# A change to a kernel

A Trainium2 kernel in Tile. Each change is traced through the code before it is run; then its result is given, and at the end why.

## The inputs

From the reference program:

~~~python
D_MODEL = 1024
BATCH = 1
SEQ = 1024
DEPTH = 1
EPS = 1e-6
GMLP_WIDTH = 768
GMLP_GROUPS = 4
GMLP_GROUP_DIM = GMLP_WIDTH // GMLP_GROUPS
GMLP_CHUNK = 128
HEAD_DIM = 64
HEADS_PER_GROUP = 4
DILATED_GROUPS = ((128, 1), (512, 4), (2048, 16))
N_ATTN_GROUPS = 3
N_ATTN_HEADS = N_ATTN_GROUPS * HEADS_PER_GROUP
ATTN_WIDTH = N_ATTN_HEADS * HEAD_DIM
ATTN_OUT_WIDTH = HEADS_PER_GROUP * HEAD_DIM
ATTN_BLOCK = 128
ROPE_THETA = 500000.0
ROT_DIM = HEAD_DIM // 4
N_BRANCHES = 2
IN_WIDTH = 2 * GMLP_WIDTH + 3 * ATTN_WIDTH + N_BRANCHES * D_MODEL
D_FF = 2816
CONV_WIDTH = 3
kernel_name = "hybrid_gmlp_dilated_attn_convffn"
_drawn_inputs = setup_inputs
def setup_inputs(seed: int = 0) -> dict:
    key = jax.random.key(seed)
    ks = jax.random.split(key, 16)
    f32 = jnp.float32
    nrm = lambda k, shape, scale: jax.random.normal(k, shape, f32) * scale
    return {
        "x": nrm(ks[0], (BATCH, SEQ, D_MODEL), 1.0),
        "positions": jnp.broadcast_to(jnp.arange(SEQ, dtype=jnp.int32), (BATCH, SEQ)),
        "mix_norm_g": 1.0 + nrm(ks[1], (DEPTH, D_MODEL), 0.02),
        "w_in": nrm(ks[2], (DEPTH, D_MODEL, IN_WIDTH), D_MODEL ** -0.5),
        "gmlp_norm_g": 1.0 + nrm(ks[3], (DEPTH, GMLP_WIDTH), 0.02),
        "w_spatial": nrm(ks[4], (DEPTH, GMLP_GROUPS, GMLP_CHUNK, GMLP_CHUNK), GMLP_CHUNK ** -0.5),
        "b_spatial": 1.0 + nrm(ks[5], (DEPTH, GMLP_GROUPS, GMLP_CHUNK), 0.1),
        "w_branch_a": nrm(ks[6], (DEPTH, GMLP_WIDTH, D_MODEL), GMLP_WIDTH ** -0.5),
        "w_branch_b": nrm(ks[7], (DEPTH, ATTN_OUT_WIDTH, D_MODEL), ATTN_OUT_WIDTH ** -0.5),
        "w_out": nrm(ks[8], (DEPTH, D_MODEL, D_MODEL), D_MODEL ** -0.5),
        "ffn_norm_g": 1.0 + nrm(ks[9], (DEPTH, D_MODEL), 0.02),
        "w_up": nrm(ks[10], (DEPTH, D_MODEL, 2 * D_FF), D_MODEL ** -0.5),
        "conv_w": nrm(ks[11], (DEPTH, CONV_WIDTH, D_FF), CONV_WIDTH ** -0.5),
        "conv_b": nrm(ks[12], (DEPTH, D_FF), 0.01),
        "w_down": nrm(ks[13], (DEPTH, D_FF, D_MODEL), D_FF ** -0.5),
        "final_norm_g": 1.0 + nrm(ks[14], (D_MODEL,), 0.02),
    }
def setup_inputs(seed=0):
    import zlib
    import numpy as np
    out = dict(_drawn_inputs(seed))
    spreads = {}
    factors = {'mix_norm_g': 4.562,
     'gmlp_norm_g': 8.0,
     'ffn_norm_g': 11.238,
     'conv_b': 31.624,
     'final_norm_g': 8.244}
    for name, (base, spread) in spreads.items():
        noise = np.random.default_rng([zlib.crc32(name.encode()), seed]).standard_normal(out[name].shape)
        drawn = base * np.exp(spread * noise) if base else spread * noise
        out[name] = __import__('jax').numpy.asarray(drawn.astype(out[name].dtype))
    for name, factor in factors.items():
        out[name] = (out[name] * factor).astype(out[name].dtype)
    return out
~~~

## The kernel

This version passes the check below. Parts that the changes do not touch are left out, as marked.

~~~python
from contextlib import ExitStack
from fractions import Fraction
import numpy as np
import concourse.bass as bass
import concourse.tile as tile
from concourse import mybir
from concourse._compat import with_exitstack
from concourse.masks import make_identity
F32 = mybir.dt.float32
F32R = mybir.dt.float32r
BF16 = mybir.dt.bfloat16
I32 = mybir.dt.int32
# ... lines 13 to 21 left out
HALF = 512
# ... lines 23 to 27 left out
NFF = DFF // P
# ... lines 29 to 37 left out
def inv_two_pi_parts(n):
# ... lines 39 to 43 left out
    for i in range(n):
        unit = Fraction(1, 2 ** (14 + 12 * i))
        c = (rest / unit).__floor__()
        parts.append(float(c * unit))
        rest -= c * unit
    return parts
def input_pairs():
# ... lines 51 to 55 left out
    for p in range(3):
        pairs.append(("zv", p))
# ... lines 58 to 65 left out
    for dt in (0, 1, 2, 3, "zu", 4, 5, 6, 7):
        if dt == "zu":
            for p in range(3):
                pairs.append(("zu", p))
                cols += run(OFF_U + 256 * p, 256)
        else:
            pairs.append(("ga", dt))
# ... lines 73 to 93 left out
):
# ... lines 95 to 118 left out
    QK = KT // 2
    NK = NFF // 2
# ... lines 121 to 134 left out
    def to_parts(hi, lo, src, lo_eng):
        nc.scalar.activation(hi, src, AF.Copy)
        fn = lambda: lo_eng.tensor_tensor(lo, src, f32(hi), ALU.subtract)
        if written[0] and lo_eng is nc.vector:
            waiting.append(fn)
        else:
            fn()
    def low(n):
        for _ in range(min(n, len(waiting))):
            waiting.pop(0)()
    def write_order():
        stack = ExitStack()
        stack.enter_context(
            tc.manual_schedule(engines={mybir.EngineType.DVE, mybir.EngineType.Activation})
        )
        written[0] = True
        return stack
    def end_order(stack):
        low(len(waiting))
        written[0] = False
        stack.close()
    def rms_scale(name, src, width, junk):
# ... lines 157 to 159 left out
        nc.gpsimd.tensor_scalar(me, ms, 1.0 / width, EPS, ALU.mult, ALU.add)
# ... lines 161 to 163 left out
    def load_broadcast(dst, src):
        nc.sync.dma_start(dst, src.partition_broadcast(P).rearrange("q o d -> q (o d)"))
    clock = [0]
    pending = {}
    def after(lag, fn):
        pending.setdefault(clock[0] + lag, []).append(fn)
    def tick():
        clock[0] += 1
        for fn in pending.pop(clock[0], []):
            fn()
    def drain():
        while pending:
# ... lines 176 to 179 left out
    def left_parts(rows_of, name, src, part):
        arena, row = rows_of[name]
        for kt in range(QK):
            t = left[name, kt] = two(arena, row + kt)
            c = part * HALF + kt * P
            hi, lo = (t[:, a].rearrange("p (b t) -> p b t", b=4) for a in range(2))
            to_parts(hi, lo, src[:, :, c : c + P], nc.vector)
    PAIRS, _ = input_pairs()
    NP_IN = len(PAIRS)
# ... lines 189 to 192 left out
    cxp = cx_stack.enter_context(tc.tile_pool(name="cxp", bufs=1))
# ... lines 194 to 198 left out
    C = [cpool.tile([P, 2, 1024], F32, name=f"C{i}") for i in range(2)]
    C.append(cxp.tile([P, 2, 1024], F32, name="C2"))
# ... lines 201 to 211 left out
    def weight_sums(st_a, st_v, t3s, key, name, t3_tile, sum_eng):
        if name == "P6":
            b11, b12, b22 = (flat(x) for x in (st_a[:, :QK], st_v[:, :QK], st_v[:, QK:]))
            t3s[key] = t3_tile()
            sum_eng.tensor_tensor(t3s[key], b22, b12, ALU.subtract)
            nc.vector.tensor_tensor(b12, b12, b11, ALU.subtract)
            nc.vector.tensor_tensor(b11, b22, b12, ALU.subtract)
        elif name == "P4":
            b21, t2 = flat(st_a[:, QK:]), flat(st_a[:, :QK])
            sum_eng.tensor_tensor(b21, b21, t2, ALU.subtract)
    def weight_src(st_a, st_v, t3s, key, name):
        if name == "P7":
            return t3s.pop(key).rearrange("p (k c) -> p k c", k=QK)
        st = st_a if name in ("P1", "P2", "P6", "P4") else st_v
        return st[:, QK:] if name in ("P2", "P4", "P3") else st[:, :QK]
# ... lines 227 to 233 stand in the diff
            raws[n, 0], raws.get((n, 1)), in_t3, n, name,
            lambda: wt.tile([P, HALF], F32, name=f"wt3_{n}", tag="t3", bufs=1), nc.vector,
        )
    def in_split(n, name):
        i = counts["in_op"]
        counts["in_op"] += 1
        op = G1[:, 4 + i % OPS_IN, :].rearrange("p (a k c) -> p a k c", a=2, k=QK)
        src = weight_src(raws[n, 0], raws.get((n, 1)), in_t3, n, name)
        in_ops[n, name] = op
        return (
            lambda: nc.scalar.activation(op[:, 0], src, AF.Copy),
            lambda: nc.vector.tensor_tensor(op[:, 1], src, f32(op[:, 0]), ALU.subtract),
        )
    def in_op(n, name):
        if (n, name) not in summed:
# ... lines 249 to 255 stand in the diff
    in_order += [(FIRST + 1, name) for name in ("P2", "P6", "P7", "P5", "P4", "P3")]
    for n in range(FIRST + 2, NP_IN):
        in_order += [(n, name) for name in ("P1", "P6", "P2", "P7", "P5", "P4", "P3")]
    in_ready = {"load": 0, "op": 0}
    def in_ahead(i, far, look):
        while in_ready["load"] < min(i + far, len(in_order)):
            n, name = in_order[in_ready["load"]]
            if name == "P1" or name == "P6":
                in_load(n, int(name == "P6"))
            in_ready["load"] += 1
        while in_ready["op"] < min(i + look, len(in_order)):
# ... lines 267 to 273 stand in the diff
    def x_half(kt, h):
        return X[:, kt, h * HALF : (h + 1) * HALF]
    def load_x(h, kts):
        for kt in kts:
            nc.sync.dma_start(x_half(kt, h), xt[kt, :, h * HALF : (h + 1) * HALF])
    rows_of = [
        [C[2][:, 0], C[2][:, 1], YC[:, 0], YC[:, 1]], [C[1 + b // 2][:, b % 2] for b in range(4)]
    ]
# ... lines 282 to 288 left out
    def load_lead(kt, cs=slice(0, HALF)):
# ... lines 290 to 294 left out
    for kt in range(1, KT):
# ... lines 296 to 308 left out
        for _ in range(n):
# ... lines 310 to 318 left out
    def root(h):
        me = small.tile([P, 4], F32, name=f"me_x{h}", tag="me4", bufs=2)
        rs = rss[h] = small.tile([P, 4], F32, name=f"rs_x{h}", tag="rs4", bufs=2)
        for cs in (slice(0, 3), slice(3, 4)):
            n = cs.stop - cs.start
            nc.gpsimd.tensor_scalar(me[:, cs], mss[h][:, cs], 1.0 / D, EPS, ALU.mult, ALU.add)
            nc.gpsimd.tensor_tensor(rs[:, cs], me[:, cs], mhalf.to_broadcast([P, n]), ALU.pow)
    dgs = [YC[:, i, upper] for i in range(2)]
    def diagonal(h):
        for b in range(4):
            dg, rs = dgs[h][:, b * P : (b + 1) * P], rss[h][:, b : b + 1]
            nc.vector.tensor_scalar(dg, ident, rs, (-1.0, 1.0)[h], ALU.mult, ALU.mult)
# ... lines 331 to 343 left out
    def in_left(name, k):
        arena, row = IN_ROWS[name]
        for kt in (2 * k, 2 * k + 1):
            left[name, kt] = two(arena, row + kt)
        rows = arena[:, row + 2 * k : row + 2 * k + 2, :]
        hi, lo = rows[:, :, lower], rows[:, :, upper]
        src = Z[:, 2 * k : 2 * k + 2] if name == "S1" else pair_of(k, *QUARTERS[name])
        if name in NEGATED:
            return (
                lambda: nc.scalar.activation(hi, src, AF.Copy, scale=-1.0),
                lambda: nc.vector.scalar_tensor_tensor(
                    lo, src, -1.0, f32(hi), ALU.mult, ALU.subtract
                ),
            )
        return (
            lambda: nc.scalar.activation(hi, src, AF.Copy),
            lambda: nc.vector.tensor_tensor(lo, src, f32(hi), ALU.subtract),
# ... lines 361 to 363 left out
    def both(*items):
        for item in items:
            for fn in item:
                fn()
    U_ROWS = {(0, 0): (R, 4), (0, 1): (R, 8), (1, 0): (G1, 0), (1, 1): (G0, 4)}
    raw_x = {}
    def raw_left(h, kt, n=2):
# ... lines 371 to 375 left out
        hi, lo = rows[:, :, lower], rows[:, :, upper]
        return (
            lambda: nc.scalar.activation(hi, xs, AF.Copy),
            lambda: nc.vector.tensor_tensor(lo, xs, f32(hi), ALU.subtract),
        )
    def scale_x(h, kt, bc):
        xs = x_half(kt, h)
        nc.vector.scalar_tensor_tensor(xs, xs, chan[:, kt : kt + 1], bc, ALU.mult, ALU.mult)
# ... lines 384 to 411 left out
    LEFT = {"P1": "A11", "P2": "A12", "P6": "S2", "P7": "S3", "P5": "S1", "P4": "A22", "P3": "S4"}
    SHARED = {"P2": "P1", "P4": "P7", "P3": "P5"}
    in_banks = {}
    held = []
    def in_product(n, name):
# ... lines 417 to 419 left out
        elif name == "P1" or n >= 3:
# ... lines 421 to 424 left out
        op = in_ops.pop((n, name))
        for i, (w, a, kt) in enumerate(HIGH_FIRST):
# ... lines 427 to 434 left out
        if (n, name) == (FIRST, "P4"):
            held.append(lambda: in_evict(n, name, acc))
        else:
            in_evict(n, name, acc)
            while held:
                held.pop()()
    def in_evict(n, name, acc):
        kind, _ = PAIRS[n]
        func = FUNC.get(kind, AF.Copy)
        src = in_turn(n, acc)
        c11, c12, c21, c22 = (c_half(n, i, h) for h in range(2) for i in range(2))
        add = nc.vector.tensor_tensor
# ... lines 447 to 450 left out
        if name == "P1":
            nc.scalar.activation(c12, src, AF.Copy)
        elif name == "P6":
            add(c12, c12, src, ALU.add)
        elif name == "P2":
            nc.scalar.activation(c11, src, func)
            in_final(n, 0, 0)
        elif name == "P7":
            add(c22, c12, src, ALU.add)
        elif name == "P5":
            add(c22, c22, src, ALU.add)
            final(1, 1, c22)
        elif name == "P4":
# ... lines 464 to 470 left out
    def lead_op(kt, a, cs=slice(0, HALF)):
        arena, row = LEAD_ROWS[kt // QK]
        return two(arena, row + kt % QK)[:, a, cs]
    def lead_parts(kt, cs=slice(0, HALF)):
        hi, lo, src = lead_op(kt, 0, cs), lead_op(kt, 1, cs), lead_w[kt][:, cs]
        gain = chan[:, kt : kt + 1]
        return (
            lambda: nc.scalar.activation(hi, src, AF.Copy, scale=gain),
            lambda: nc.vector.scalar_tensor_tensor(
                lo, src, gain, f32(hi), ALU.mult, ALU.subtract
            ),
        )
    def lead_pass(b, kt, p, cs=slice(0, HALF)):
# ... lines 484 to 496 left out
    def lead_step(blocks, kt, cs=slice(0, HALF)):
# ... lines 498 to 511 left out
    def in_final(n, i, h):
        kind, p = PAIRS[n]
        ct = c_tile(n)
        hs = slice(h * HALF, (h + 1) * HALF)
        if kind == "zv":
            if (i, h) in ((0, 1), (1, 0)):
                for bb in range(2):
                    after(5 + bb if h else 4 + bb, lambda b=4 * h + 2 * bb: turn_v(ct, b))
# ... lines 520 to 523 left out
        elif kind == "qa":
            if (i, h) == (1, 0):
                turned(n)
                for r, o in ((0, "q"), (64, "k")):
                    nc.sync.dma_start(qkd[p, o][64:128, :], ct[r : r + 64, 1, :])
        elif kind == "qc":
            if (i, h) == (1, 0):
                for t, o in enumerate("qk"):
                    nc.sync.dma_start(qkd[p, o][128:256, :], ct[:, t, :])
        elif kind == "v":
            if (i, h) == (1, 0):
                attention(p, ct)
        elif kind == "ga":
            nc.sync.dma_start(gated[i, p, :, hs], ct[:, i, hs])
# ... lines 538 to 544 stand in the diff
            o = (b + k // 2) * P
            nc.tensor.transpose(pt[:, k * P : (k + 1) * P], ct[:, k % 2, o : o + P], ident)
        nc.scalar.activation(
            zv["V"][:, b : b + 2], pt.rearrange("p (b c) -> p b c", b=2), AF.Copy
        )
    ms_lead = small.tile([P, NB], F32, name="ms_lead", tag="ms8", bufs=1)
    def square_lead(bs):
        junk = tr_tile(f"sq_{bs[0]}")
# ... lines 553 to 557 left out
        nc.gpsimd.tensor_scalar(ms, ms, 1.0 / GW, EPS, ALU.mult, ALU.add)
    def norm_v(b):
# ... lines 560 to 563 left out
        nc.gpsimd.tensor_scalar(me, ms, 1.0 / GW, None, ALU.mult)
# ... lines 565 to 567 left out
        def scale():
            for t in (lead_value(b), v):
                nc.vector.tensor_scalar(t, t, rs, None, ALU.mult)
        after(2, scale)
    def spatial(b):
# ... lines 573 to 581 left out
        for c in order:
# ... lines 583 to 586 left out
            if c % 3 == 1:
                for s in range(2):
                    hs = slice(s * 64, s * 64 + 64)
                    nc.tensor.matmul(
                        acc[hs], v[:, hs], wspT[:, (c * 2 + s) // 3, :], start=True, stop=True
# ... lines 592 to 594 left out
        for c in order:
            v, acc = place(c)
            nc.vector.scalar_tensor_tensor(
                v, acc, chan[:, 8 + c : 9 + c], b_bc[:, c, :], ALU.mult, ALU.add
# ... lines 599 to 630 left out
    def turned(n):
# ... lines 632 to 635 left out
        def rope():
            _, g = PAIRS[n]
            for h in range(2):
                def part(ap):
                    hs = slice(h * HALF, (h + 1) * HALF)
                    if not g:
                        return ap[:, hs]
# ... lines 643 to 645 left out
                nc.vector.tensor_tensor(part(sw), part(sw), sin, ALU.mult)
                nc.vector.tensor_tensor(part(t), part(t), cos, ALU.mult)
# ... lines 648 to 657 left out
    class Attend:
# ... lines 659 to 668 left out
        def load(self):
            got = []
            for o in "qk":
# ... lines 672 to 676 left out
                got.append(t)
            self.q_raw, self.k_raw = got
        def turn(self):
            qs = self.qs = at.tile([P, NH, P], F32R, name=f"qs_{self.name}", tag="qs", bufs=1)
            nc.scalar.activation(qs, self.q_raw, AF.Copy)
            nc.vector.tensor_tensor(
                qs[64:P], self.q_raw[64:P], f32(qs[64:P]), ALU.subtract
            )
            to_parts(kring[:, self.slot, 0], kring[:, self.slot, 1], self.k_raw, nc.vector)
        def score(self):
# ... lines 687 to 689 left out
            for h in range(NH):
                dst = sc[:, h % 2, h // 2, :]
                if self.has_prev:
                    for part in range(2):
                        keys = kring[:, s0 : s1 + 1 : s1 - s0, part, h, :]
                        nc.tensor.matmul(
                            dst, self.qs[:, h, :], keys, start=part == 0, stop=part == 1
                        )
                else:
                    nc.tensor.matmul(dst, self.qs[:, h, :], kring[:, s0, :, h, :], start=True, stop=True)
            lo = 0 if self.has_prev else P
# ... lines 701 to 715 left out
            for h in range(NH):
                nc.vector.tensor_tensor_reduce(
                    out=pr_t[:, h, lo:256],
                    in0=sc[:, h % 2, h // 2, 0 : 256 - lo],
# ... lines 720 to 728 left out
            nc.vector.tensor_scalar(nm, mx, -0.125, None, ALU.mult)
            for h in range(NH):
                nc.scalar.activation(
                    pr_t[:, h, lo:256], pr_t[:, h, lo:256], AF.Exp,
# ... lines 733 to 735 left out
        def turn_p(self):
            pT = at.tile([P, NH * 2, P], F32, name=f"pT_{self.name}", tag="pT", bufs=1)
            for q in range(0, len(self.blocks), 4):
# ... lines 739 to 743 left out
                dst = pT[:, q : q + 4, :]
                src = pp.rearrange("p (i t) -> p i t", i=4)
                if q == 0:
                    nc.scalar.activation(dst, src, AF.Copy)
                else:
                    nc.vector.tensor_copy(dst, src)
# ... lines 750 to 767 left out
        def combine(self, pu):
            T, st = self.T, self.st
            others = []
            for g in (1, 2):
                t = at.tile([P, UW], F32, name=f"ld_{g}_{T}", tag=f"ld{g}", bufs=1)
                nc.sync.dma_start(t, scratch[g][T * P : (T + 1) * P, :])
                others.append(t)
# ... lines 775 to 783 left out
            for g in range(3):
                nc.vector.tensor_tensor(w[:, g, :], nmin, nms[g], ALU.subtract)
            nc.scalar.activation(w, w, AF.Exp)
            for g in range(3):
                nc.vector.tensor_tensor(wd[:, g, :], w[:, g, :], dens[g], ALU.mult)
# ... lines 789 to 792 left out
            nc.vector.tensor_tensor(w, w, zb, ALU.mult)
# ... lines 794 to 798 left out
            nc.vector.tensor_tensor(v4(yb), v4(pu), wb(0), ALU.mult)
            for g in (1, 2):
                o = others[g - 1]
                nc.gpsimd.tensor_tensor(v4(o[:, 0:256]), v4(o[:, 0:256]), wb(g), ALU.mult)
# ... lines 803 to 821 left out
    def attention(g, ct):
        vts = {}
        def turn_v(T):
            pt = tr_tile(f"avt_{g}_{T}")
            for i in range(2):
                nc.tensor.transpose(
                    pt[:, i * P : (i + 1) * P], ct[:, i, T * P : (T + 1) * P], ident
# ... lines 829 to 835 left out
    def open_attention():
# ... lines 837 to 852 left out
                out=m, in_=m, compare_op=ALU.is_ge, fill=NEG,
                base=0, pattern=[[-1, P]], channel_multiplier=1,
            )
        def parity_mask():
            pg = tr_tile("pg")
            nc.tensor.matmul(pg[:, :P], sign, sign, start=True, stop=True)
            nc.vector.tensor_scalar(mask2, pg[:, :P], 1.0, -0.5 * NEG, ALU.subtract, ALU.mult)
            causal(mask2)
# ... lines 861 to 867 stand in the diff
    def wd_load(kt):
        if kt < NK:
            for j in range(2):
                for k in range(2):
                    t = wd.tile([P, HALF], F32, name=f"wd{j}{k}_{kt}", tag=f"wd{j}{k}")
                    nc.sync.dma_start(t, w_quarter(j, k, kt))
                    wd_raw[kt, j, k] = t
    def wd_sums(kt):
# ... lines 876 to 888 stand in the diff
            t = two(R, 8 * h + c)
            to_parts(t[:, 0], t[:, 1], ya[:, c, hs] if c < NCT else YC[:, c - NCT, hs], nc.vector)
    wstaged, wunits, gates, merged = {}, {}, {}, {}
    def load_b(dt):
        st, cs = wstaged[dt], slice(dt * P, (dt + 1) * P)
        nc.sync.dma_start(st[:, 0:6, :], wa_t[:, :, cs])
        nc.sync.dma_start(st[:, 6:8, :], wb_t[:, :, cs])
# ... lines 896 to 899 left out
    def prep_b(dt):
        if dt < KT:
            his, los = [], []
            for hf in range(2):
                if dt < 2:
                    i = counts["in_op"]
                    counts["in_op"] += 1
                    arena, row = G1, 4 + i % OPS_IN
                else:
                    arena, row = WB_ROWS[dt][hf]
                op = arena[:, row, :].rearrange("p (a k c) -> p a k c", a=2, k=QK)
                hi, lo = op[:, 0], op[:, 1]
                to_parts(hi, lo, wstaged[dt][:, hf * 4 : hf * 4 + 4, :], nc.vector if dt < 2 else nc.gpsimd)
                his.append(hi)
# ... lines 914 to 922 stand in the diff
            t = ps_x.tile([P, 2, HALF], F32, name=name, tag="sc")
            rot_halves.extend((t[:, 1], t[:, 0]))
        return rot_halves.pop()
    def beginning():
        nc.scalar.dma_start(chan, per_channel)
        chain, wide, turns = rot_tables(
            nc, lent, [[YC[:, i, lower], YC[:, i, upper]] for i in range(2)],
            rot_bank, ident, pos, YC,
        )
        def some(n):
            for _ in range(min(n, len(chain))):
                chain.pop(0)()
        halves, first, then = (slice(0, 256), slice(256, HALF)), range(4), range(4, 8)
# ... lines 936 to 938 left out
        for cs in halves:
            lead_step(first, 0, cs)
        for kt in range(1, QK):
            both(raw_left(0, kt, 1))
            both(lead_parts(kt))
            lead_step(first, kt)
# ... lines 945 to 949 left out
        lead_step(first, 4)
        lead_step(first, 5)
# ... lines 952 to 959 left out
        for p in range(3):
            if p == 1:
                bc0 = spread(0)
            for b in first:
# ... lines 964 to 966 left out
        for b in first:
# ... lines 968 to 975 left out
        for kt in range(KT):
# ... lines 977 to 988 left out
        for hi, _ in a11:
# ... lines 990 to 998 left out
        for _, lo in a11:
            lo()
        for hi, _ in a12:
# ... lines 1002 to 1006 left out
        for _, lo in a12:
            lo()
        in_ahead(0, 9, 2)
        s2 = left_of("S2")
        square_lead(first)
        s2[0][0]()
        lead_step(then, 6)
        in_sums(FIRST, "P6")
        p6 = in_split(FIRST, "P6")
        in_ready["op"] += 1
        x_sum(2, 1)
        in_product(FIRST, "P1")
# ... lines 1019 to 1023 left out
        in_sums(FIRST, "P4")
# ... lines 1025 to 1027 left out
        for hi, _ in s3:
# ... lines 1029 to 1034 left out
    def split_of(n, name):
        late[n, name] = in_split(n, name)
        in_ready["op"] += 1
    def meanwhile(i):
        if i == 0:
            split_of(FIRST, "P7")
            late[FIRST, "P7"][0]()
# ... lines 1042 to 1047 left out
            late[FIRST, "P7"][1]()
            s3[1][1]()
            in_ahead(0, 9, 5)
        elif i == 2:
            for b in (4, 5):
                lead_final(b)
            split_of(FIRST, "P4")
            late[FIRST, "P4"][0]()
            for _, lo in late["S1"]:
                lo()
            for hi, _ in a22:
                hi()
        elif i == 3:
            late[FIRST, "P4"][1]()
            for _, lo in a22:
                lo()
# ... lines 1064 to 1066 left out
            split_of(FIRST + 1, "P1")
            late[FIRST + 1, "P1"][0]()
        elif i == 4:
            late[FIRST + 1, "P1"][1]()
            split_of(FIRST, "P3")
            for fn in late[FIRST, "P3"]:
                fn()
            for _, lo in late["S4"]:
                lo()
# ... lines 1076 to 1082 left out
        elif i == 6:
            in_sums(FIRST + 1, "P6")
            split_of(FIRST + 1, "P6")
            late[FIRST + 1, "P6"][0]()
        elif i in (7, 8, 9, 10):
            if i == 7:
                late[FIRST + 1, "P6"][1]()
                in_ahead(i, 9, 4)
                in_sums(FIRST + 1, "P4")
# ... lines 1092 to 1094 left out
        elif i == 12:
            some(99)
            for fn in wide[:4]:
                fn()
        elif i == 13:
            for fn in wide[4:10]:
                fn()
        elif i == 14:
            for fn in wide[10:]:
                fn()
        elif i in (15, 16, 17, 18):
            turns.pop(0)()
    ordered = ExitStack()
    ordered.enter_context(
        tc.manual_schedule(engines={mybir.EngineType.DVE, mybir.EngineType.Activation})
    )
    some, steps_left, wide, turns, a22, s3 = beginning()
    for i, (n, name) in enumerate(in_order):
# ... lines 1113 to 1118 stand in the diff
        if i:
            in_product(n, name)
        if (n, name) == (FIRST + 1, "P5"):
            sums_ahead(i)
        meanwhile(i)
        if i == ORDERED:
            ordered.close()
        if n == 2 and name == "P3":
# ... lines 1127 to 1130 left out
        if PAIRS[n] == ("v", GROUPS[0]) and name == "P6":
            while pending:
                tick()
            zv_stack.close()
            cx_stack.close()
            open_attention()
        if PAIRS[n] == ("ga", 3) and name == "P3":
            drain()
            at_stack.close()
            ps_x_stack.close()
# ... lines 1141 to 1151 stand in the diff
                load_b(dt)
# ... lines 1153 to 1163 stand in the diff
    b_stack, wp_stack, c_stack = ExitStack(), ExitStack(), ExitStack()
    big = ctx.enter_context(tc.tile_pool(name="big", bufs=1, reuse_waits="tile"))
    Y = big.tile([P, 8, 1024], F32, name="Y")
    tp = b_stack.enter_context(tc.tile_pool(name="tp", bufs=4, reuse_waits="tile"))
    leadp = c_stack.enter_context(tc.tile_pool(name="leadp", bufs=1, reuse_waits="tile"))
    lead = leadp.tile([P, 3, 1024], F32R, name="lead", tag="lead")
    wp = wp_stack.enter_context(tc.tile_pool(name="wp", bufs=4, reuse_waits="tile"))
# ... lines 1171 to 1192 left out
        for n, kt in enumerate(kts):
# ... lines 1194 to 1205 left out
    osum = {n: dram.tile([P, QK, HALF], F32, name=f"o{n}") for n in ("T1", "T2", "T3", "T4")}
# ... lines 1207 to 1213 left out
    def wo_sums(kt):
        b11, b12, b21, b22 = wo_quarters(kt)
        for dst, a, b, op in (
            (b22, b22, b12, ALU.subtract), (b12, b12, b11, ALU.subtract),
            (b11, b22, b11, ALU.add), (b21, b21, b11, ALU.subtract),
        ):
            nc.vector.tensor_tensor(dst, a, b, op)
        for n, t in (("T3", b22), ("T1", b12), ("T2", b11), ("T4", b21)):
# ... lines 1222 to 1228 left out
    def mix_sums(kt):
        a11, a12, a21, a22 = (mix_quarter(i, j, kt) for i in range(2) for j in range(2))
        tt, sub = nc.vector.tensor_tensor, ALU.subtract
# ... lines 1232 to 1240 left out
    OSEQ = ("P1", "P2", "P6", "P5", "P3", "P7", "P4")
    B_OF = {"P1": "B11", "P2": "B21", "P6": "T2", "P7": "T3", "P5": "T1", "P4": "T4", "P3": "B22"}
# ... lines 1243 to 1273 left out
    def merge(dt, h, pa, pb):
        gt = gates[dt, h]
        nc.vector.tensor_tensor(gt[:, 0, :], gt[:, 0, :], pa, ALU.mult)
        nc.vector.tensor_tensor(gt[:, 1, :], gt[:, 1, :], pb, ALU.mult)
        i, j, kt = h, dt // QK, dt % QK
# ... lines 1279 to 1289 left out
    for dt in range(LAST_B):
        if dt > 0:
            prep_b(dt + 1)
# ... lines 1293 to 1302 left out
    last_b = write_order()
    prep_b(KT - 1)
# ... lines 1305 to 1324 left out
    for fn in (s1, s3, s2):
        fn()
# ... lines 1327 to 1350 left out
    for kt in range(3):
# ... lines 1352 to 1363 left out
    gsum = {n: dram.tile([NK, P, HALF], F32, name=f"g{n}") for n in ("S1", "S2", "S3")}
# ... lines 1365 to 1376 left out
    order = [(ff, name) for name in ("P1", "P2") for ff in LEADS]
    order += [(ff, name) for ff in LEADS[:2] for name in ("P6", "P7", "P5", "P4", "P3")]
    for ff in range(3, NFF):
        ahead = [(ff + 1, "P1"), (ff + 1, "P2")] if ff < NFF - 1 else []
        order += [(ff, "P6"), *ahead[:1], (ff, "P7"), (ff, "P5"), *ahead[1:], (ff, "P4"), (ff, "P3")]
    last_p2 = order.index((NFF - 1, "P2"))
    plain_rows = {(0, 0): (R, 4), (0, 1): (R, 5), (1, 0): (R, 6), (1, 1): (R, 7)}
    def up_row(ff, name):
        i = order.index((ff, name))
# ... lines 1386 to 1390 left out
    def up_op(ff, name):
        if name == "P5":
# ... lines 1393 to 1397 left out
        lo_eng = nc.vector if name in ("P2", "P5", "P4") or (ff in LEADS and name == "P1") else free
        weight_op(
            upst[ff, 0], upst.get((ff, 1)), t3s, ff, name, lambda: temp(f"t3_{ff}"),
# ... lines 1401 to 1404 left out
    def up_ahead(loads, opened):
        while ready["load"] < min(loads, len(order)):
            ff, name = order[ready["load"]]
            if name in ("P1", "P6"):
                up_load(ff, int(name == "P6"))
            ready["load"] += 1
        while ready["op"] < min(opened, len(order)):
# ... lines 1412 to 1418 left out
    def turn_h(b, bank):
        xn = xns.pop(b)
        for c in range(2):
# ... lines 1422 to 1427 left out
            dst = Y[:, b, c * HALF : (c + 1) * HALF] if c or b < 4 else s3[:, b - 4, :]
            nc.vector.tensor_tensor(
                dst.rearrange("p (k t) -> p k t", k=4),
                pt.rearrange("p (k t) -> p k t", k=4),
                gain.unsqueeze(2).to_broadcast([P, 4, P]),
                ALU.mult,
# ... lines 1434 to 1437 left out
    def out_ahead(loads, opened):
        while out_done["load"] < min(loads, 14):
# ... lines 1440 to 1444 left out
        while out_done["op"] < min(opened, 28):
# ... lines 1446 to 1450 left out
    def out_bank(name, blk):
        if blk == 3:
            return tr_tile(f"wo_{name}_{blk}")
        if name in ("P1", "P5"):
# ... lines 1455 to 1468 left out
    def scale_h(b):
        xn = xns[b] = [temp(f"xn_{b}_{c}") for c in range(2)]
        nc.scalar.activation(xn[0], Y[:, b, lower], AF.Copy, scale=scales[b])
        nc.vector.tensor_scalar(xn[1], Y[:, b, upper], scales[b], None, ALU.mult)
    def out_result(name, blk, acc):
        q11, q12, q21, q22 = quarters(blk)
        tt = nc.vector.tensor_tensor
        if name == "P1":
            nc.scalar.activation(q22, acc, AF.Copy)
        elif name == "P2":
            tt(q11, q11, acc, ALU.add)
            square_h(blk, 0)
        elif name == "P6":
            tt(q22, q22, acc, ALU.add)
            tt(q21, q21, q22, ALU.add)
        elif name == "P5":
# ... lines 1485 to 1487 left out
        elif name == "P3":
# ... lines 1489 to 1493 left out
        elif name == "P7":
# ... lines 1495 to 1505 left out
        kt = s % QK
# ... lines 1507 to 1516 left out
    own = s3 = junk = None
# ... lines 1518 to 1520 left out
    for kt in range(4):
        residual(0, 0, kt)
    out_ahead(4, 4)
    for j, name in enumerate(OSEQ):
# ... lines 1525 to 1529 left out
        for n in range(4):
# ... lines 1531 to 1537 left out
            low(BEFORE.get(s, 9))
            if name == "P1":
                for blk in range(3) if n == 2 else range(n, n + n // 3):
                    out_result(name, blk, accs[blk])
                if n == 3:
                    own = leadp.tile([P, 6, HALF], F32, name="own", tag="lead")
                    s3, junk = own[:, 0:4, :], own[:, 4, 0 : HALF // 2].bitcast(BF16)
# ... lines 1545 to 1549 left out
            out_ahead((s + 4) // 2 + 3, 28 if name == "P7" else 4 * (j + 1) + min(4, n + 2))
            if name == "P2":
# ... lines 1552 to 1558 left out
            if name == "P6" and n == 0:
# ... lines 1560 to 1572 left out
            low(AFTER.get(s, 0))
# ... lines 1574 to 1586 left out
    ge_first = [own[:, 5], own[:, 4]]
# ... lines 1588 to 1599 left out
    def end_taps(cv, src, ff, edge):
        for j, o in ((1, 1), (0, 2)):
            nc.vector.scalar_tensor_tensor(
                cv[:, o:], src[:, : HALF - o], cw(j, ff), cv[:, o:], ALU.mult, ALU.add
            )
            if edge is not None:
                nc.vector.scalar_tensor_tensor(
                    cv[:, :o], edge[:, 2 - o :], cw(j, ff), cv[:, :o], ALU.mult, ALU.add
# ... lines 1608 to 1610 left out
    def sums_load(ff):
        if NK <= ff < NFF:
            nc.sync.dma_start(spare[ff % 3], gd[ff - NK, :, upper])
    def sums_g(ff):
        t, g0, g1 = spare[ff % 3], ge_of(ff, 0), ge_of(ff, 1)
        if ff < NK:
            nc.vector.tensor_tensor(t, g0, g1, ALU.subtract)
            nc.sync.dma_start(gsum["S3"][ff], t)
        else:
            nc.vector.tensor_tensor(t, t, g1, ALU.add)
            nc.sync.dma_start(gsum["S1"][ff - NK], t)
# ... lines 1622 to 1625 left out
    def plain_product_up(h, which, beside):
# ... lines 1627 to 1631 left out
        for n in range(KT):
# ... lines 1633 to 1639 left out
            for fn in beside.get(n, ()):
                fn()
        return acc
    def up_product(ff, name, beside=None):
        opened = name not in SHARED
        if name == "P1":
# ... lines 1646 to 1651 left out
        op = ops.pop((ff, name))
        for i, (w, a, kt) in enumerate(HIGH_FIRST):
# ... lines 1654 to 1663 left out
        add = nc.vector.tensor_tensor
        if name == "P1":
            t1s[ff] = temp(f"t1_{ff}")
            nc.scalar.activation(t1s[ff], acc, AF.Copy)
        elif name == "P2":
# ... lines 1669 to 1671 left out
        elif name == "P6":
            add(u2, t1s.pop(ff), acc, ALU.add)
        elif name == "P7":
# ... lines 1675 to 1677 left out
        elif name == "P5":
            add(v, v, acc, ALU.add)
        elif name == "P4":
            add(c21, u2, acc, ALU.add)
            convolve(ge1, c21, ff, edges.pop(ff), beside)
            nc.gpsimd.tensor_tensor(ge1, ge1, v, ALU.mult)
            store_g(ff, 1, ge1)
        else:
            add(c12, u2, acc, ALU.add)
            nc.gpsimd.tensor_tensor(ge0, ge0, c12, ALU.mult)
            store_g(ff, 0, ge0)
    SEQ = ("P1", "P6", "P2", "P7", "P5", "P4", "P3")
    A_OF = {
        "P1": ("A11",), "P2": ("A12",), "P6": ("S1", "A11"), "P7": ("S3",), "P5": ("S1",),
        "P4": ("A22",), "P3": ("A12", "S2"),
    }
    SLOT_ROWS = (12, 14, 0, 2, 4, 6, 8, 10)
    steps = [(j, kt) for j in range(7) for kt in range(NK)]
# ... lines 1696 to 1698 left out
    def left_quarter(a, kt):
# ... lines 1700 to 1702 left out
        return gd[j * NK + kt, :, i * HALF : (i + 1) * HALF]
    def down_load(s):
        j, kt = steps[s]
        b = B_OF[SEQ[j]]
        b_src = wsum[b][kt] if b in wsum else w_quarter(int(b[1]) - 1, int(b[2]) - 1, kt)
        got = []
        for n, src in [(a, left_quarter(a, kt)) for a in A_OF[SEQ[j]]] + [("b", b_src)]:
            t = dr.tile([P, HALF], F32, name=f"d{n}_{j}_{kt}", tag="raw")
            nc.sync.dma_start(t, src)
            got.append(t)
        raw[s] = got
    def down_op(s):
        j, kt = steps[s]
        row = SLOT_ROWS[s % 8]
        op = R[:, row : row + 2, :].rearrange("p o (a c) -> p o a c", a=2)
        a, *less, b = raw.pop(s)
        for t in less:
            nc.vector.tensor_tensor(a, a, t, ALU.subtract)
        if SEQ[j] == "P6":
# ... lines 1722 to 1725 left out
    def down_ahead(loads, opened):
        while done["op"] < min(opened, len(steps)):
            down_op(done["op"])
            done["op"] += 1
        while done["load"] < min(loads, len(steps)):
            down_load(done["load"])
            done["load"] += 1
    def sums_h(b):
        tt, sub = nc.vector.tensor_tensor, ALU.subtract
# ... lines 1735 to 1742 left out
    def beginning_up():
# ... lines 1744 to 1761 left out
        tt(ge_of(0, 0), ge_of(0, 0), value0, ALU.mult)
        store_g(0, 0, ge_of(0, 0))
        (p4, q4, r4, s4), (p5, q5, r5, s5), (p6, q6, r6, s6), (p7, q7, r7, s7) = map(sums_h, range(4, 8))
        up_product(1, "P1")
        up_ahead(7, 4)
        for fn in (p4, p5, q4, p6, q5):
            fn()
        low(1)
        up_product(2, "P1")
        up_ahead(7, 5)
        for fn in (r4, p7, q6, r5):
            fn()
        low(1)
        up_product(3, "P1")
        up_ahead(7, 6)
        for fn in (q7, r6, s4, r7):
            fn()
        low(1)
        left_parts(UP_ROWS, "S2", Y[:, 0:4], 0)
        for ff in LEADS:
            up_product(ff, "P2")
        for fn in (s5, s6, s7):
            fn()
# ... lines 1785 to 1794 left out
        end_taps(ge_of(0, 1), gate1, 0, edges.pop(0))
# ... lines 1796 to 1801 left out
        tt(ge_of(0, 1), ge_of(0, 1), value1, ALU.mult)
# ... lines 1803 to 1805 left out
        up_product(1, "P6")
        low(1)
        up_product(1, "P7")
        up_ahead(17, 11)
        low(1)
        up_product(1, "P5")
        up_ahead(17, 12)
        first_taps(1, lambda: up_ahead(17, 13))
        up_product(1, "P4", lambda: up_ahead(17, 14))
        low(1)
        up_product(1, "P3")
        sums_g(0)
        up_ahead(17, 15)
        up_product(2, "P6")
        low(1)
        up_product(2, "P7")
        up_ahead(18, 16)
        up_product(2, "P5")
# ... lines 1824 to 1826 left out
        up_product(2, "P4", lambda: up_ahead(20, 19))
        low(1)
        up_ahead(20, 20)
        up_product(2, "P3")
        low(1)
        up_product(3, "P6")
        up_ahead(24, 21)
        up_product(4, "P1")
        low(1)
        first_taps(3, lambda: up_ahead(24, 22))
        up_product(3, "P7")
        low(1)
        up_ahead(24, 23)
        up_product(3, "P5")
        up_ahead(24, 24)
        low(2)
        up_product(4, "P2", lambda: up_ahead(27, 26))
        low(2)
        up_product(3, "P4")
        up_product(3, "P3")
    def first_taps(ff, beside=None):
        keep_edge(ff, banks[ff, "P2"])
        convolve(ge_of(ff, 0), banks[ff, "P2"], ff, None, beside)
    beginning_up()
    OPEN = (0, 1, 2, 2, 2, 3, 4)
    for i, (ff, name) in enumerate(order):
        if i < 23:
            continue
        if i <= last_p2:
            up_ahead(i + 9, i + 4)
            if written[0] and name in ("P2", "P4"):
# ... lines 1858 to 1863 left out
            if i == last_p2:
                end_order(last_b)
        else:
            if i == last_p2 + 1:
                last_u = write_order()
            made = len(waiting)
            ahead = lambda: (up_ahead(i + 9, i + 4), down_ahead(2 * (i - last_p2 + 1), OPEN[i - last_p2 - 1]))
            if name == "P4":
# ... lines 1872 to 1876 left out
            if (ff, name) == (NFF - 1, "P5"):
# ... lines 1878 to 1884 left out
    def down_bank(j, blk):
# ... lines 1886 to 1888 left out
        if SEQ[j] in ("P1", "P5"):
            return acc_tile(name)
        return ps_d.tile([P, HALF], F32, name=name, tag="dn")
    CONTINUES = {"P2": "P1", "P4": "P7", "P3": "P5"}
    def down_step(accs, s, blk):
        j, kt = steps[s]
        for i, (w, a) in enumerate(PASSES):
            nc.tensor.matmul(
                accs[blk], dops[s][:, 0, a, blk * P : (blk + 1) * P], dops[s][:, 1, w, :],
                start=SEQ[j] not in CONTINUES and kt == 0 and i == 0,
                stop=kt == NK - 1 and i == 2,
# ... lines 1900 to 1911 left out
    def square(b, c):
# ... lines 1913 to 1917 left out
        if c == 0:
            nc.vector.tensor_tensor(Y[:, b, cs], Y[:, b, cs], final_bc[:, cs], ALU.mult)
# ... lines 1920 to 1928 left out
    def store_upper(b, rs, cs):
        nc.vector.scalar_tensor_tensor(
            Y[:, b, cs], Y[:, b, cs], rs, final_bc[:, cs], ALU.mult, ALU.mult
# ... lines 1932 to 1952 left out
    def down_done(name, blk, acc):
# ... lines 1954 to 1956 left out
        if name == "P1":
            nc.scalar.activation(q22, acc, AF.Copy)
        elif name == "P6":
# ... lines 1960 to 1962 left out
        elif name == "P2":
            tt(q11, q11, acc, ALU.add)
            square(blk, 0)
        elif name == "P7":
            tt(q22, q22, acc, ALU.add)
            tt(q22, q22, x22[blk], ALU.add)
        elif name == "P5":
            tt(q22, q22, acc, ALU.add)
            square(4 + blk, 1)
        elif name == "P4":
# ... lines 1973 to 1977 left out
        else:
            tt(q12, q12, acc, ALU.add)
            square(blk, 1)
            while finished:
                finished.pop(0)()
            if blk < 2:
                finished.append(finish_block(blk))
    banks_d, finished = {}, []
    s = 0
    for j, name in enumerate(SEQ):
# ... lines 1988 to 1992 left out
        together = NK if name != "P3" else NK - 4
        for kt in range(together):
# ... lines 1995 to 2004 left out
            if s == 6:
                end_order(last_u)
# ... lines 2007 to 2013 left out
        if name == "P3":
            last_d = write_order()
        for blk in range(4):
            for kt in range(together, NK):
                down_step(accs, s + kt - together, blk)
            down_done(name, blk, accs[blk])
    end_order(last_d)
# ... lines 2021 to 2023 left out
def finish_rms(nc, small, mhalf, sq, name, *last):
    me = small.tile([P, 3], F32, name=f"fm_{name}", tag="me")
    before = EPS
    for i, eng in enumerate((nc.gpsimd, *last)):
        eng.tensor_scalar(
            me[:, i : i + 1], sq[:, i : i + 1], 1.0 / D, before, ALU.mult, ALU.add
        )
        before = me[:, i : i + 1]
# ... lines 2032 to 2034 left out
def rot_tables(nc, lent, wides, bank, ident, pos, out):
# ... lines 2036 to 2046 left out
    def step(fn, *args):
        steps.append(lambda: fn(*args))
    def reduce(v):
        k = n[:, 0 : v.shape[1]]
        step(nc.vector.tensor_copy, k, v)
        step(nc.vector.tensor_tensor, v, v, k, ALU.subtract)
# ... lines 2053 to 2055 left out
    step(
# ... lines 2057 to 2060 left out
        ALU.mult,
    )
    def halves():
        nc.scalar.activation(a1.bitcast(F32R), ang, AF.Copy)
        nc.vector.tensor_tensor(a2, ang, a1, ALU.subtract)
    steps.append(halves)
# ... lines 2067 to 2123 left out
def kernel(**inputs):
# ... lines 2125 to 2129 left out
    for name in _INS:
        a = np.ascontiguousarray(laid[name])
        arrays[f"in_{name}_dram"] = a
        args.append(
            nc.dram_tensor(
# ... lines 2135 to 2137 left out
    for i, (shape, dtype) in enumerate(_OUTS):
        dt = mybir.dt.from_np(np.dtype(dtype))
        args.append(nc.dram_tensor(f"out_{i}_dram", shape, dt, kind="ExternalOutput").ap())
# ... lines 2141 to 2144 left out
~~~

## The check

Each version is built for the chip and then run in the instruction-level simulator with its race detector on. The run must end, and the outputs must be finite and agree with the reference within bounds. A version can fail by a data race, a semaphore race, a deadlock, NaN or inf, wrong values, a read of memory that it has not written, or a refusal by the build. The simulator fills memory that was never written with NaN and refuses most reads of bytes that still belong to an earlier tile. Tile gives a tile its slot at its first write; tiles of one tag take their slots in the order in which the code first writes them, while other ready work may be reordered; a deadlock over slots is found when the kernel is built. The race detector takes semaphore waits and drains, with what follows from them, as order. Queue order serves between TensorE's matmuls and transposes, except in the row-tile case below; on another engine it does not order a compute instruction's write after an earlier compute instruction's read, whatever the distance. It also counts as data races, when nothing orders them, two engines on one PSUM bank and 32-partition quadrant, reads included; two matmuls from different row tiles of one tiling mode into one bank and quadrant; and two Pool instructions in which different Q7 cores both read or both write the same 16 partitions, the cores being counted from each operand's start partition. A wait on an engine's compute instruction covers its earlier compute instructions. Most reads of SBUF or PSUM bytes last written under another tensor's name are refused, padding included.

## Change 1, to the kernel above

~~~diff
--- before.py
+++ after.py
@@ -227,7 +227,10 @@
     def weight_op(st_a, st_v, t3s, key, name, t3_tile, op, sum_eng, lo_eng):
         weight_sums(st_a, st_v, t3s, key, name, t3_tile, sum_eng)
         to_parts(op[0], op[1], weight_src(st_a, st_v, t3s, key, name), lo_eng)
-    summed = set()
+    summed, own, late_ops = set(), [], []
+    def run_late():
+        while late_ops:
+            late_ops.pop(0)()
     def in_sums(n, name):
         summed.add((n, name))
         weight_sums(
@@ -249,7 +252,10 @@
             in_sums(n, name)
         hi, lo = in_split(n, name)
         hi()
-        lo()
+        if own:
+            late_ops.append(lo)
+        else:
+            lo()
     ORDERED = 18
     in_order = [(FIRST, name) for name in ("P1", "P2", "P6", "P7", "P5", "P4")]
     in_order += [(FIRST + 1, "P1"), (FIRST, "P3")]
@@ -267,7 +273,7 @@
             in_op(*in_order[in_ready["op"]])
             in_ready["op"] += 1
     def sums_ahead(i):
-        if 7 < i <= ORDERED and in_order[in_ready["op"]] not in summed:
+        if (7 < i <= ORDERED or own and in_ready["op"] < len(in_order)) and in_order[in_ready["op"]] not in summed:
             in_sums(*in_order[in_ready["op"]])
     swap0 = wt.tile([P, S], F32, name="ones", tag="swap", bufs=1)
     ones, lent = swap0[:, 0:P], swap0[:, P:]
@@ -538,7 +544,8 @@
         else:
             c = 2 * p + i
             ys = ya[:, c, hs]
-            nc.vector.tensor_tensor(ys, ys, ct[:, i, hs], ALU.mult)
+            fn = lambda: nc.vector.tensor_tensor(ys, ys, ct[:, i, hs], ALU.mult)
+            late_ops.append(fn) if own else fn()
     def turn_v(ct, b):
         pt = tr_tile(f"vt_{b}")
         for k in range(4):
@@ -861,7 +868,7 @@
         causal(mask[:, P : 2 * P])
         after(8, parity_mask)
     wsum = {n: dram.tile([NK, P, HALF], F32, name=f"w{n}") for n in ("T1", "T2", "T3", "T4")}
-    wd_raw = {}
+    wd_raw, wd_pieces = {}, []
     wd = ya = None
     def w_quarter(j, k, kt):
         return w_down_t[:, j * NK + kt, k * HALF : (k + 1) * HALF]
@@ -876,13 +883,14 @@
         if not 0 <= kt < NK:
             return
         b11, b12, b21, b22 = (wd_raw.pop((kt, j, k)) for j in range(2) for k in range(2))
-        for dst, a, b, op in (
-            (b22, b22, b12, ALU.subtract), (b12, b12, b11, ALU.subtract),
-            (b11, b22, b11, ALU.add), (b21, b21, b11, ALU.subtract),
+        for n, dst, a, b, op in (
+            ("T3", b22, b22, b12, ALU.subtract), ("T1", b12, b12, b11, ALU.subtract),
+            ("T2", b11, b22, b11, ALU.add), ("T4", b21, b21, b11, ALU.subtract),
         ):
-            nc.vector.tensor_tensor(dst, a, b, op)
-        for n, t in (("T3", b22), ("T1", b12), ("T2", b11), ("T4", b21)):
-            nc.sync.dma_start(wsum[n][kt], t)
+            def piece(n=n, dst=dst, a=a, b=b, op=op):
+                nc.vector.tensor_tensor(dst, a, b, op)
+                nc.sync.dma_start(wsum[n][kt], dst)
+            wd_pieces.append(piece)
     def y_parts(h, cs):
         hs = slice(h * HALF, (h + 1) * HALF)
         for c in cs:
@@ -914,9 +922,10 @@
                 los.append(lo)
             wunits[dt] = (his, los)
     OWN = in_order.index((PAIRS.index(("ga", 3)), "P3"))
-    WD_STEPS = [OWN + 1 + k for k in (-1, 2, 7, 12, 17, 21, 24, 28, 31, 35, 38, 41)]
+    WD_PACE = "0 1010110 1010110 1011110 2022110 2022110 2022111 20".replace(" ", "")
     at_stack, zv_stack, ya_stack = ExitStack(), ExitStack(), ExitStack()
     ps_x_stack = ExitStack()
+    wd_step = 0
     rot_halves = []
     def rot_bank(name):
         if not rot_halves:
@@ -1113,6 +1122,7 @@
         in_ahead(i, 9, 4 if i > 7 else 0)
         if (n, name) != (FIRST + 1, "P5"):
             sums_ahead(i)
+        run_late()
         if PAIRS[n][0] == "zu" and name == "P1":
             for c in range(2 * PAIRS[n][1], 2 * PAIRS[n][1] + 2):
                 nc.sync.dma_start(ya[:, c, :], mixd[c])
@@ -1141,11 +1151,19 @@
             wd = ya_stack.enter_context(tc.tile_pool(name="wd", bufs=2, reuse_waits="tile"))
             yap = ya_stack.enter_context(tc.tile_pool(name="yap", bufs=1, reuse_waits="tile"))
             ya = yap.tile([P, NCT, S], F32, name="ya")
-            own = write_order()
+            own.append(write_order())
             written[0] = False
-        if i in WD_STEPS:
-            wd_load(WD_STEPS.index(i))
-            wd_sums(WD_STEPS.index(i) - 1)
+            wd_load(0)
+            wd_load(1)
+            wd_sums(0)
+            wd_step = 1
+        if i > OWN:
+            for _ in range(int((WD_PACE + "0" * 9)[i - OWN])):
+                wd_pieces.pop(0)()
+                if not wd_pieces and wd_step < NK:
+                    wd_sums(wd_step)
+                    wd_step += 1
+                    wd_load(wd_step)
         if n == NP_IN - 1 and name == "P1":
             for dt in range(2):
                 wstaged[dt] = wt.tile([P, KT, P], F32, name=f"wbs_{dt}", tag="wr")
@@ -1153,11 +1171,11 @@
         if n == NP_IN - 1 and name in ("P1", "P6", "P2", "P7"):
             k = ("P1", "P6", "P2", "P7").index(name)
             y_parts(k // 2, range(4 * (k % 2), 4 * (k % 2) + 4))
-        if n == NP_IN - 1 and name == "P5":
+        if n == NP_IN - 1 and name == "P4":
             prep_b(0)
     drain()
     prep_b(1)
-    end_order(own)
+    end_order(own[0])
     ya_stack.close()
     c_in.close()
     w_stack.close()
~~~

### Trace

1. Hunks in order.
 - `summed, own, late_ops`: `own` becomes a list, and `late_ops` and `run_late` are new.
 - `in_op`: `lo` (a DVE write of half of a G1 operand row) is queued once `own` is non-empty.
 - `sums_ahead`: it also runs after `own` opens and alters the raw weight tiles in place.
 - `zu` multiply into `ya`: queued likewise.
 - `wd_raw, wd_pieces`: a new list.
 - `wd_sums`: one piece per sum, each with its DMA to `wsum[n][kt]`.
 - `WD_PACE` replaces `WD_STEPS`, and `wd_step` is new.
 - Main loop: `run_late()` comes before the product.
 - The `wd` pool (tags wd00 to wd11, bufs=2) is primed at OWN, with pops paced afterwards.
 - `prep_b(0)` moves from P5 to P4, and `end_order(own[0])` follows.

2. `own` and `late_ops` at module level of the function. `own.append(write_order())` stores the ExitStack and `end_order(own[0])` closes it. The later `own = s3 = junk = None` rebinds the same name. Could the closures misread it? The last `in_op` and `in_final` calls of this phase precede that line. Closed.

3. Arithmetic inside a `wd_sums` piece. The order is b22-=b12, b12-=b11, b11=b22+b11, b21-=b11, the same as before. Each DMA stores `dst` after its own sum, and later pieces only read b22 and b11. Default arguments bind n, dst, a, b and op; `kt` comes from the call's own frame. The values are right for every piece that runs.

4. Slots of `wd`. Loads 0 and 1 fill both buffers of each tag. `wd_load(2)` is written only after the four pieces of kt 0 have been emitted. Its first write waits for readers that already exist, so no cycle arises.

5. Do all pieces run? NFF = 2816 // 128 = 22, so NK = 11. The old list agrees: it has 12 steps, the last of which calls `wd_sums(10)`. Eleven calls of four pieces make 44 pieces.
 Index 0 of the string is never used, because of `if i > OWN`. Digit sums:
 - "1010110" = 4
 - "1010110" = 4
 - "1011110" = 5
 - "2022110" = 8
 - "2022110" = 8
 - "2022111" = 9
 - "20" = 2
 The total is 40, and the padding adds zeros.

6. Running the pops by hand.
 - First trips: offset 1 pops T3 of kt 0, offset 3 T1, offset 5 T2, offset 6 T4. The list is then empty, so `wd_sums(1)` runs, `wd_step` = 2 and `wd_load(2)` follows. Offsets 8 to 13 do kt 1.
 - Middle: offsets 15 to 20 pop five, and the running total is 13 at offset 21.
 - Then 21 at offset 28, 29 at offset 35 and 38 at offset 42.
 - Offset 43 pops two and makes 40. The list empties, `wd_step` is 10, so `wd_sums(10)` appends four closures, `wd_step` = 11, and `wd_load(11)` does nothing.
 - Offset 44 pops 0, and so do offsets 45 to 49.

7. Could anything else run the last four? `wd_pieces` is a new name, and every use of it is in the diff: the append, the pop and the emptiness test. After the loop, `drain()` advances `pending`, not this list, and `end_order` calls `low`, which pops `waiting`. `ya_stack.close()` then closes the pool. So `wsum["T1".."T4"][10]` are never written.

8. Who reads them? `down_load` takes `wsum[b][kt]` for P6 (T2), P7 (T3), P5 (T1) and P4 (T4), with `steps` covering `for kt in range(NK)`, so kt = 10 is included. The DMA `nc.sync.dma_start(t, src)` copies 128 x 512 floats of DRAM that nothing wrote. The simulator fills such bytes with NaN. That is certain on every schedule.

9. Deferred `lo` against `sums_ahead`. The loop order is `in_ahead`, `sums_ahead`, `run_late`. At offset 5, `in_ahead` opens index i+3, which is offset 8, a P1: `hi()` reads `st_a[:, :QK]`, and `lo` waits in `late_ops`. Next, `in_order[in_ready["op"]]` is P6 of the same n and is not summed, so `in_sums` runs and writes `nc.vector.tensor_tensor(b11, b22, b12, ALU.subtract)` with b11 = `st_a[:, :QK]`. Does `lo` still need the old b11? `weight_src` gives P1 `st[:, :QK]` of `st_a`, and `lo` subtracts `hi` from it. It therefore gets b22-b12+b11 less the rounded b11.
 Tile orders the accesses as written, so this is no race. The P1 operand has a wrong low half, and finite wrong gates and `zu` values follow. This second fault repeats for each later pair.

10. The other positions of that pattern. With P5 opened and P4 summed next, P4 writes `st_a[:, QK:]` while P5 reads `st_v[:, :QK]`, which are disjoint. P6 opened takes its sums before its split, and the next name is P2, for which `weight_sums` has no branch. The P7 source is the t3 tile, popped at `in_split` and read by `lo` in the same iteration's `run_late`, before a later P6 allocates the tag. Only P1 suffers.

11. Operand readiness. `run_late()` stands before `in_product(n, name)`, and operands open three steps ahead, so a product never reads a `lo` half not yet emitted.

12. Queued `ya` multiply. `in_final` for `zu` appends it, and the next iteration's `run_late` emits it. The reader `y_parts` starts at the last pair, four `ga` pairs after the last `zu`. The `ct` half is read before the C buffer's next result, since `run_late` precedes `in_product`. This closes.

13. `prep_b(0)` one product later. Its row is `4 + i % OPS_IN` in G1 by the shared counter. Tile's tracked dependencies hold readers before the overwrite, and `counts` advances in the same sequence because all 49 operands are already open. The value of OPS_IN is unseen.

14. Weighing. Two faults stand, both certain. The P1 low halves give finite wrong numbers, seen only when the outputs are compared. The forty pops for forty-four pieces leave slice 10 of all four `wsum` tensors unwritten, and the down projection reads them during the run, before any comparison. The forecast is a read of never-written DRAM, with NaN as its visible trace if the run is allowed to go on.

Verdict before the run: it reads memory that it has not written, or goes out of bounds (chance of passing: 3 in 100).

### Result

The version produced NaN or inf.

~~~text
NonfiniteError: wT2_157 has 65536 nan elements, 100%
~~~

## Trying a fix

Steps 5 to 8 hold: `wT2_157` is `wsum["T2"]`, first read at P6; its 65536 nan elements are slice 10, 128 x 512. `WD_PACE` must pop 44 pieces, not 40. Step 9's P1 fault also needs mending: its `lo` must precede the P6 sums.

~~~diff
--- before.py
+++ after.py
@@ -253,5 +253,5 @@
         hi, lo = in_split(n, name)
         hi()
-        if own:
+        if own and name != "P1":
             late_ops.append(lo)
         else:
@@ -923,5 +923,5 @@
             wunits[dt] = (his, los)
     OWN = in_order.index((PAIRS.index(("ga", 3)), "P3"))
-    WD_PACE = "0 1010110 1010110 1011110 2022110 2022110 2022111 20".replace(" ", "")
+    WD_PACE = "0 1010110 1010110 1011110 2022110 2022110 2022111 2022".replace(" ", "")
     at_stack, zv_stack, ya_stack = ExitStack(), ExitStack(), ExitStack()
     ps_x_stack = ExitStack()
~~~

Offsets 45 and 46 now pop two pieces each, so the digits sum to 44, every slice 10 is stored, and the list is never popped empty. All lie within the 49 trips and before `ya_stack.close()`. P1's low half reads b11 before `in_sums` alters it; the other deferred halves read untouched bytes. The remaining risk is a slot or ordering fault in left-out lines that the NaN stopped from showing. Chance of passing: 84 in 100.

The patched version passed the check.

The pass confirms that 44 pops leave no unwritten slice for the down projection; no chip ran the patched version. It cures the fault and gives up only the deferral of P1's `lo`. Moving `run_late()` before `sums_ahead(i)` would also put P1's `lo` ahead of the P6 sums. It would give up more, since every other deferred `lo` would then come ahead of `sums_ahead` as well. In the forecast, "never popped empty" should read that no pop meets an empty list: the last pop of each batch does empty it. The P1 edit was never tested alone, so the run does not prove that it was needed; the code gives the reason.

## Why change 1 failed

Every queued piece needs a pop, the last batch's four included. That follows from the code, and the check's NaN fill exposes the omission. Before the change `wd_sums` emitted its sums and stores at once, so no piece could be left over. A chip would be harmed too: the down projection would multiply by whatever the DRAM held (not run).

The second rule is that both halves of a split must read the same value of their source, the one the product needs, so no in-place sum of that source may be written between them. P6 is split after its sum, and both of its halves read the result; P1 must be split wholly before that sum. `in_op` used to call `lo()` at once, ahead of `sums_ahead`.

The trace in hindsight. The cause was right; the check reported it as NaN, where the final forecast put a read of never-written memory first and NaN as its trace. Steps 5 to 8 decided it. The failing run stopped at the NaN and so left step 9 without a comparison of values. By the code that step holds, for the P1 operands at offsets 8, 15, 22, 29, 36 and 43. The patched version does not have this fault, since P1's `lo` is emitted at once. Step 12 leans on the left-out `c_tile`, and step 13 leaves OPS_IN unseen; the patched version keeps both orders and passed.

To carry over. When straight calls become queued pieces popped by a hand-written pace string, add up the digits within the loop's reach and compare them with the pieces queued, the last batch included. When half of a split is deferred, check that no in-place sum of its source is written between the two halves.
